# A change to a kernel

A Trainium2 kernel in raw Bass. Each change is traced through the code before it is run; then its result is given, and at the end why.

## The inputs

From the reference program:

~~~python
D_MODEL = 2048
BATCH = 1
SEQ = 256
DEPTH = 1
MIX_WIDTH = D_MODEL
DIFF_WIDTH = MIX_WIDTH // 2
MLA_WIDTH = MIX_WIDTH - DIFF_WIDTH
DH_DIFF = 64
DV_DIFF = 2 * DH_DIFF
H_DIFF = DIFF_WIDTH // DV_DIFF
QK_NOPE = 128
QK_ROPE = 64
QK_HEAD = QK_NOPE + QK_ROPE
V_MLA = 128
H_MLA = MLA_WIDTH // V_MLA
Q_LORA = 512
KV_LORA = 256
ROPE_THETA = 10000.0
D_FF = ((8 * D_MODEL + 3 * 256 - 1) // (3 * 256)) * 256
REL_BUCKETS = 32
REL_MAX_DIST = 128
Q_BLOCK = 128
EPS = 1e-6
Q_DIFF_COLS = H_DIFF * 2 * DH_DIFF
K_DIFF_COLS = H_DIFF * 2 * DH_DIFF
V_DIFF_COLS = H_DIFF * DV_DIFF
IN_COLS = Q_DIFF_COLS + K_DIFF_COLS + V_DIFF_COLS + Q_LORA + KV_LORA + QK_ROPE
CONV_WIDTH = D_MODEL // 2
CONV_K = 3
HEAD_DIM = 128
ATTN_WIDTH = D_MODEL // 2
N_HEADS = ATTN_WIDTH // HEAD_DIM
D_FF_2 = 4 * D_MODEL
BLOCK_Q = 128
SPLIT_SIZES = (CONV_WIDTH, CONV_WIDTH, CONV_WIDTH,
               ATTN_WIDTH, ATTN_WIDTH, ATTN_WIDTH,
               N_HEADS, D_MODEL, D_MODEL)
def setup_inputs(seed=0):
    out = dict(first_inputs(seed))
    for name, value in second_inputs(seed + 1).items():
        if name != "x":
            out[name + "_2"] = value
    return out
def setup_inputs(seed=0):
    import zlib
    import numpy as np
    out = dict(_drawn_inputs(seed))
    spreads = {}
    factors = {'g_norm1': 8.0,
     'g_q_diff': 8.0,
     'g_k_diff': 8.0,
     'lambda_vecs': 8.0,
     'g_subln': 8.0,
     'g_q_a': 8.0,
     'g_kv_a': 8.0,
     'g_q_mla': 8.0,
     'g_k_mla': 8.0,
     'g_norm2': 6.931,
     'g_mix_2': 3.077,
     'b_gate_2': 8.0,
     'g_mlp_2': 15.387,
     'g_final_2': 7.314,
     'b_f_2': 4.275}
    for name, (base, spread) in spreads.items():
        noise = np.random.default_rng([zlib.crc32(name.encode()), seed]).standard_normal(out[name].shape)
        drawn = base * np.exp(spread * noise) if base else spread * noise
        out[name] = __import__('jax').numpy.asarray(drawn.astype(out[name].dtype))
    for name, factor in factors.items():
        out[name] = (out[name] * factor).astype(out[name].dtype)
    return out
~~~

## The kernel

This version passes the check below. Parts that the changes do not touch are left out, as marked.

~~~python
import concourse.bass as bass
from concourse import mybir
from contextlib import ExitStack, contextmanager
import math
import numpy as np
F32 = mybir.dt.float32
F32R = mybir.dt.float32r
ACT = mybir.ActivationFunctionType
ALU = mybir.AluOpType
AX = mybir.AxisListType
P = 128
S = 256
TT = S // P
D = 2048
DC = D // P
NW = 512
UC = 2
DU = 2
RAW = 4
# ... lines 20 to 24 left out
F2 = 8192
# ... lines 26 to 48 left out
KV_PAIR = (0, 1, 2, 1)
# ... lines 50 to 54 left out
GAPS = [0] * 12 + [2 * ((i + 1) * 24 // 39 - i * 24 // 39) for i in range(38)] + [0] * 3 + [2]
LAST_OUT = 2 * len(GAPS) - 1
ORDER = "".join("w" + "a" * g for g in GAPS)
# ... lines 58 to 60 left out
LOADS_W = [k for k, c in enumerate(ORDER) if c == "w"]
# ... lines 62 to 65 left out
GROUPS = PROLOGUE + [(kind, 8 * pair, 8) for kind, pair in ((3, 0), (4, 0), (3, 1), (2, 0), (2, 1), (4, 1))]
LOAD_OF = [(g, r) for g, (kind, k0, n) in enumerate(GROUPS) for r in range(n)]
WIDE = len(LOAD_OF)
GT2 = PARTS.index("gt2")
# ... lines 70 to 99 stand in the diff
    if a < WIDE:
        return [LOAD_OF[a][0]] if last_of_group(a) else []
    return [len(GROUPS) + (a - WIDE) // 4] if a % 4 == 3 else []
# ... lines 103 to 125 left out
        after = [0, 1] if v == 0 else [v // DU + 1]
# ... lines 127 to 143 left out
def pieces_of(n_):
    kind, k0, n = GROUPS[n_]
# ... lines 146 to 149 left out
class Ledger:
# ... lines 151 to 153 left out
        self.per = {}
    def next(self, kind):
        self.n[kind] = self.n.get(kind, 0) + 1
        return self.value(kind, self.n[kind])
    def value(self, kind, n, times=1):
        if self.i is None or not self.per.get(kind, 0):
            return n
        return n + self.i * (times * self.per[kind])
# ... lines 162 to 165 left out
        before = dict(self.n)
        self.i, self.per = i, {"load": per.get("split", 0) // DU, **per}
# ... lines 168 to 173 left out
def build(nc, A, out, scr_bias, scr_x):
    ctx = ExitStack()
    with ctx:
        def sb(name, shape, dt=F32, c=ctx):
            return c.enter_context(nc.sbuf_tensor(name, shape, dt))
        def sem(name):
            return ctx.enter_context(nc.semaphore(name))
# ... lines 181 to 187 left out
        mixT_hi = sb("mixT_hi", [P, DC, S], F32R)
        mixT_lo = sb("mixT_lo", [P, DC, S], F32R)
        with ExitStack() as c1:
            actT_hi = sb("actT_hi", [P, DC, S], F32R, c1)
            actT_lo = sb("actT_lo", [P, DC, S], F32R, c1)
        with ExitStack() as c1:
            q_nope = sb("q_nope", [P, H, S], F32, c1)
            k_nope = sb("k_nope", [P, H, S], F32, c1)
            q_rope = sb("q_rope", [P, H // 2, S], F32, c1)
            k_rope = sb("k_rope", [P, H // 2, S], F32, c1)
            v_mla = sb("v_mla", [P, TT, H * P], F32, c1)
# ... lines 199 to 204 stand in the diff
        tsum = sb("tsum", [P, 2, UC * NW])
        tmp = tsum[:, 0, :].rearrange("p (a n) -> p a n", a=2)
        probs = tsum[:, 1, :].rearrange("p (a s) -> p a s", a=4)
# ... lines 208 to 213 left out
        pairT = att[:, 0:2 * S].rearrange("p (c s) -> p c s", c=2)
        mixed = att[:, 2 * S:4 * S].rearrange("p (n s) -> p n s", n=4)
# ... lines 216 to 228 left out
        half = sb("half", [P, 16])
# ... lines 230 to 257 left out
        r_mix, r_mix2, r_mlp = kpe[:, 0, 0:TT], kpe[:, 0, TT:2 * TT], kpe[:, 1, 0:TT]
# ... lines 259 to 261 left out
        early = [early_mix[:, 0, :], early_mix[:, 1, :], wide[:, 0, :], wide[:, 1, :]]
        qT = x_res[:, 0, :].rearrange("p (h s) -> p h s", h=H)
        kT = x_res[:, 1, :].rearrange("p (h s) -> p h s", h=H)
# ... lines 265 to 270 stand in the diff
        lgt2 = acc[2][:, :, 0:S]
        attT3 = att[:, 2 * S:2 * S + 3 * P]
        raw_in = [sem(f"raw_in{i}") for i in range(RAW)]
        early_in = [sem(f"early_in{i}") for i in range(PRO_RING)]
        hi_ready = sem("hi_ready")
        lo_ready = sem("lo_ready")
# ... lines 277 to 283 left out
        tmp_ready = sem("tmp_ready")
        tmp_used = sem("tmp_used")
        stg_ready = sem("stg_ready")
        act_ready = sem("act_ready")
# ... lines 288 to 299 left out
        dch = sem("dch")
# ... lines 301 to 350 left out
        y_scaled = sem("y_scaled")
        y_out = sem("y_out")
        mixed_ready = sem("mixed_ready")
# ... lines 354 to 359 stand in the diff
                    -1: [("qkN", 2), ("v", 4)], 0: [("qkT", 2)], 7: [("qk", 1)], 9: [("qkN", 1)], 11: [("qkT", 1)],
                    15: [("qk", 3)], 17: [("qkN", 3)], 19: [("qkT", 3)], 23: [("v", 5)]}.get(v, [])
            w = v - 24
# ... lines 363 to 385 left out
        def heads_at(u, exp_lag=0):
            todo = []
            order = (("haE", 1), ("ha", 0)) if exp_lag else (("ha", 0), ("haE", 0))
            for s, lag in (("hT", 3), ("ho", 4), ("haW", 1 + exp_lag)) + order:
                if u >= lag and (u - lag) % 2 == 0 and (u - lag) // 2 < H:
# ... lines 391 to 397 stand in the diff
        def _(pe):
            L = Ledger()
            def wait_bank():
# ... lines 401 to 403 left out
                if before:
                    pe.wait_ge(bank_free[b], before if L.i is None else before + L.i * (L.per["bank"] // 2))
                return b, before + 1
            def taken(fill):
                pe.wait_ge(bank_free[fill[0]], fill[1])
            def unit(p, act, k0, first, last, width=NW, todo=()):
                u = L.n.get("unit", 0)
                if first:
                    m = L.n.get(("acc", p), 0)
                    L.next(("acc", p))
                    if m:
                        pe.wait_ge(acc_free[p], L.value(("acc", p), m))
                pe.wait_ge(lo_ready, L.next("unit"))
# ... lines 417 to 427 left out
            def part_sums(a):
# ... lines 429 to 437 left out
                if a < LEAD:
                    dst = acc[2][:, g, :]
                begins, ends = (r == 0, r == n_ - 1) if a < NPRO else (a % 2 == 0, a % 2 == 1)
                if a >= LEAD:
                    if begins:
                        opened[:] = wait_bank()
                    dst = bank[opened[0]]
# ... lines 445 to 453 left out
            def part_columns(n_):
                wide_ = n_ < len(GROUPS) and GROUPS[n_][2] == 8
                pe.wait_ge(part_ready, L.value("groups", sums_of(n_), 4))
                b, _ = wait_bank()
# ... lines 458 to 465 left out
            def part_row(n_):
                pe.wait_ge(part_ready, L.value("groups", sums_of(n_), 4))
                for j in range(2):
                    b, _ = wait_bank()
# ... lines 470 to 485 left out
            def turn(src_of, n):
                b, m = wait_bank()
                for j in range(n):
                    ins = pe.transpose(bank[b][:, j * P:(j + 1) * P], src_of(j), ident)
                ins.then_inc(bank_full[b], 1)
                return b, m
# ... lines 492 to 502 left out
            def group(p, act, chunks, k0=0, width=NW, at=None, ready=None):
                for j in range(chunks // UC):
                    if ready:
                        ready(j)
                    unit(p, act, k0 + UC * j, j == 0, j == chunks // UC - 1, width)
                    if at and j in at:
                        at[j]()
# ... lines 510 to 513 left out
            def loop(count, per, body):
                with pe.Fori(0, count) as i:
                    with L.turns(i, count, per):
                        body(i)
# ... lines 518 to 637 left out
            for w in range(24, 28):
                if w == 24:
                    pe.wait_ge(tmp_used, L.n["tmp"])
                p, pair = w % 2, KV_PAIR[w - 24]
# ... lines 642 to 669 left out
            def group_by_halves(p, act, k0, n):
                u0, m = L.n["unit"], L.n[("acc", p)]
                L.next(("acc", p))
                pe.wait_ge(acc_free[p], m)
                for t in range(TT):
                    for j in range(n):
                        if t == 0:
                            pe.wait_ge(lo_ready, L.next("unit"))
                        for c in range(UC):
                            for s, (x, w) in enumerate(((0, w_hi), (0, w_lo), (1, w_hi))):
                                ins = pe.matmul(acc[p][:, t, :], act[x][:, k0 + UC * j + c, t * P:(t + 1) * P],
                                                w[:, (u0 + j) % SPL, c * NW:(c + 1) * NW],
                                                start=j == 0 and c == 0 and s == 0,
                                                stop=j == n - 1 and c == UC - 1 and s == 2)
                        if t == 1:
                            ins.then_inc(unit_used, 1)
                    if t == 0:
                        ins.then_inc(half_summed, 1)
# ... lines 688 to 693 left out
            def turn_stage(i=None):
                for k in range(0, 4, 2):
                    turn(lambda j: stg[:, (j % 2) * NW + (k + j // 2) * P:(j % 2) * NW + (k + j // 2 + 1) * P], 4)
            def down(extra, at=None, k0=0, accs=(0, 1)):
                for g in range(4):
                    if g == 0 and extra:
                        extra()
                    group(accs[g % 2], MIXT, 4, k0=k0, at=at(g) if at else None)
            def acc_taken(p):
                m = L.n[("acc", p)]
                L.next(("acc", p))
                pe.wait_ge(acc_free[p], L.value(("acc", p), m))
# ... lines 706 to 709 left out
                return ins
            def next_slot():
# ... lines 712 to 723 stand in the diff
                        acc_taken(0)
                    u = next_slot()
                    product(acc[2][:, 0, :], tok(k0, 0), u, 0, first, last)
                    product(acc[0][:, 0, :], tok(k1, 0), u, 1, first, False).then_inc(unit_used, 1)
                    u = next_slot()
                    product(acc[2][:, 1, :], x6, u, 0, first, last)
                    product(acc[0][:, 1, :], tok(k1, 1), u, 1, first, False).then_inc(unit_used, 1)
                    if first:
                        b7, _ = wait_bank()
                        b5, _ = wait_bank()
# ... lines 734 to 737 left out
                    product(bank[b5][:, :], x5, u, 0, first, last).then_inc(unit_used, 1)
# ... lines 739 to 757 left out
            def split_taken():
                n0 = L.n["bank"] - 2
                def f():
                    for n_ in (n0, n0 + 1):
                        m = n_ // 2 + 1
                        pe.wait_ge(bank_free[n_ % 2], m if L.i is None else m + L.i * (L.per["bank"] // 2))
# ... lines 764 to 766 left out
            pe.wait_ge(stg_ready, L.next("stg"))
            turn_stage()
            def ffn1(i):
                taken_ = split_taken()
                group(0, ACTT, DC)
                group(1, ACTT, DC)
                down(taken_)
                pe.wait_ge(stg_ready, L.next("stg"))
                turn_stage()
            turn_ = {"unit": 24, ("acc", 0): 3, ("acc", 1): 3, "stg": 1}
            loop(3, {**turn_, "bank": 4, "groups": 1, "load": 16}, ffn1)
# ... lines 778 to 784 stand in the diff
            loop(S_TURNS - 1, {"unit": S_SLOTS, ("acc", 0): 1, ("acc", 1): 3, ("acc", 2): 3, "stg": 1, "bank": 4}, ffn1s)
            ffn1s(None)
            taken_ = split_taken()
            group(0, ACTT, DC)
            group(1, ACTT, DC)
            def last_hidden():
                pe.wait_ge(stg_ready, L.next("stg"))
# ... lines 792 to 796 left out
            def halfT(k, what):
                src = (sq, stg)[what]
                if k == 0:
                    if what == 0:
                        pe.wait_ge(stg_ready, L.next("stg"))
                    else:
                        pe.wait_ge(act_ready, L.next("act"))
# ... lines 804 to 816 left out
            def copyT(g):
                pe.wait_ge(act_ready, L.next("act"))
# ... lines 819 to 899 left out
            for p in range(2):
                group(p, MIXT, DC, at={3: lambda p=p: x_group(10 + p)})
            ready = normed_ready()
            group(2, ACTT, DC, at={1: lambda: x_group(12)}, ready=ready)
# ... lines 904 to 929 stand in the diff
            def load(view, i=None, per=0, width=NW, kind="w"):
                k = n[0]
# ... lines 932 to 935 left out
                if before:
                    count = before.count(before[-1])
                    each = 1 if before[-1] == "a" else DU
# ... lines 939 to 945 stand in the diff
                        sem_, m = even_used, count // 2 + 1
                    else:
                        sem_, m = bank_full[odd_bank[a][0]], odd_bank[a][1]
                    sp.wait_ge(sem_, m if i is None or not step else i * step + m)
                kc = view.shape[1]
                dst = raw[:, k % RAW, :].rearrange("p (k n) -> p k n", k=kc)[:, :, 0:width]
                sp.dma_start(dst, view).then_inc(raw_in[k % RAW], 16)
# ... lines 953 to 960 left out
            def columns_of(a):
                kind, k0, n_ = GROUPS[LOAD_OF[a][0]]
# ... lines 963 to 987 left out
            def group(w, row, rows_, col, width=NW, i=None, per=0):
                for r in range(row, row + rows_, 4 * P):
                    load(w[r:r + 4 * P, bass.ds(col, width)].rearrange("(k p) n -> p k n", p=P), i, per, width)
            def loop(count, per, body):
                start = n[0]
                with sp.Fori(0, count) as i:
                    body(i)
                assert n[0] - start == per and per % RAW == 0
                n[0] += (count - 1) * per
            def pairs(w, row, rows_):
                per = rows_ // (4 * P) * 2
# ... lines 999 to 1025 left out
            def down(w, row, i=None, per=0):
                for g in range(4):
                    load(w[bass.ds(row, 4 * P), g * NW:(g + 1) * NW].rearrange("(k p) n -> p k n", p=P), i, per)
# ... lines 1029 to 1048 left out
            def gates(i):
                for g in range(2):
# ... lines 1051 to 1057 left out
                    group(A["w_in_2"], 0, D, gcol, i=i, per=8)
            sp.wait_ge(attw_ready, 3 * H)
            gates(None)
# ... lines 1061 to 1071 stand in the diff
                    sp.wait_ge(done, 2 * t + n_)
                    sp.dma_start(out[0, t * P:(t + 1) * P, g * NW:(g + 1) * NW], x_res[:, t, g * NW:(g + 1) * NW]) \
                        .then_inc(y_out, 16)
            sp.wait_ge(y_out, 16 * 4 * TT)
        @block.scalar
        def _(act):
            L = Ledger()
            def link(ins):
                ins.then_inc(ach, 1)
                act.wait_ge(ach, L.next("ach"))
            def split():
                u = L.n.get("split", 0)
# ... lines 1084 to 1090 stand in the diff
                else:
                    ld = LOADS_W[slot[1]]
                    act.wait_ge(raw_in[ld % RAW], L.landed(ld))
                if u >= SPL:
                    act.wait_ge(unit_used, L.value("split", u - SPL + 1))
                if slot[0] == "sums":
                    act.activation(w_hi[:, u % SPL, :], tsum[:, slot[1], :], ACT.Copy).then_inc(hi_ready, 1)
# ... lines 1098 to 1113 left out
            def units(n, at=None):
                for j in range(n):
                    unit()
                    if at and j in at:
                        at[j]()
            def sum_ready(ago=0):
                act.wait_ge(unit_used, L.value("unit", L.n["unit"] - ago))
            def next_bank():
                m = L.n.get("bank", 0)
                L.next("bank")
                b = m % 2
                act.wait_ge(bank_full[b], m // 2 + 1 if L.i is None else m // 2 + 1 + L.i * (L.per["bank"] // 2))
                return b
            def skip_banks(n):
                L.n["bank"] = L.n.get("bank", 0) + n
            def bank_to(dst, n=NW, shape=None, weight=None):
# ... lines 1130 to 1133 left out
                scale = 1.0 if weight is None else cols2[:, ROWS2[weight][0]:ROWS2[weight][0] + 1]
# ... lines 1135 to 1143 left out
            def scaled(pair, scale, bias=None, func=None):
# ... lines 1145 to 1148 left out
                half_ = (L.n["tmp"] - 1) % 2
# ... lines 1150 to 1152 left out
                for c in range(2):
                    k = 2 * pair + c
                    if bias is None:
                        ins = act.activation(tmp[:, half_, c * S:(c + 1) * S], bank[b][:, c * S:(c + 1) * S], ACT.Copy,
                                             scale=scale[:, k:k + 1])
# ... lines 1158 to 1177 left out
            def loop(count, per, body):
                with act.Fori(0, count) as i:
                    with L.turns(i, count, per):
                        body(i)
# ... lines 1182 to 1282 left out
            def dc(h):
                b = next_bank()
                before_sums()
                for t in range(TT):
                    ins = act.activation(sq[:, t * P:(t + 1) * P], bank[b][:, t * P:(t + 1) * P], ACT.Square,
                                         scale=rr[:, t:t + 1], accum_out=ss[:, t:t + 1])
# ... lines 1289 to 1346 left out
            def silu_gate(first=False):
                sum_ready()
                if not first:
                    act.wait_ge(stg_ready, L.value("stg", L.n["stg"]))
                act.activation(sq, acc[0][:, :, :].rearrange("p t n -> p (t n)"), ACT.Silu).then_inc(act_ready, 1)
            def hidden_hi(k0=0):
                for k in (k0, k0 + 2):
                    bank_hi_to(mixT_hi[:, k:k + 2, :].rearrange("p k s -> p (k s)"))
# ... lines 1355 to 1359 left out
            def ffn1(i):
                units(24, {7: silu_gate})
                L.next("stg")
                hidden_hi()
# ... lines 1364 to 1371 stand in the diff
                act.wait_ge(gate_summed, L.next("gate"))
                act.activation(sq, sq, ACT.Silu).then_inc(act_ready, 1)
            def ffn1s(i):
                skip_banks(2)
                units(S_SLOTS, {6 * S_STEPS - 5: save_first, 6 * S_STEPS: silu_sum})
                L.next("stg")
                hidden_hi()
# ... lines 1379 to 1388 left out
            def stage(p, scale, ff=ACT.Copy):
# ... lines 1390 to 1392 left out
                ins.then_inc(act_ready, 1)
# ... lines 1394 to 1415 left out
            def qk2_out(g):
                dst = (qT, kT)[g // 2]
# ... lines 1418 to 1467 left out
            def gates(i):
                for p in range(2):
                    units(8)
                    act.wait_ge(gb_used, i * 2 + (p + 1))
                    act.activation(stg, stg, ACT.Sigmoid).then_inc(act_ready, 1)
# ... lines 1473 to 1476 left out
            for g in range(4):
                units(8, {3: lambda g=g: merged_hi(g - 1)} if g else None)
                act.wait_ge(gb_used, 4 + g + 1)
                act.activation(stg, stg, ACT.Sigmoid).then_inc(act_ready, 1)
            for g in range(4):
                units(8, {1: lambda g=g: group_sums(g - 1), 3: lambda g=g: x_scaled(g - 1, "gmlp")} if g else
                      {1: lambda: merged_hi(3)})
            def relu_stage():
# ... lines 1485 to 1500 stand in the diff
                return act.activation(sq[:, t * NW:(t + 1) * NW], x_res[:, t, 3 * NW:D], ACT.Square,
                                      accum_out=ssx[:, t, 3:4])
# ... lines 1503 to 1506 left out
            for t in range(TT):
                r = L.n["rstd"] + t
                act.wait_ge(rstd_ready, r)
                for g in range(2):
                    act.activation(x_res[:, t, g * NW:(g + 1) * NW], x_res[:, t, g * NW:(g + 1) * NW], ACT.Copy,
                                   scale=rstd[:, r % 2, 0:1]).then_inc(y_scaled, 1)
        @block.gpsimd
        def _(pool):
            made = {"r": 0, "c": 0}
            def link(ins):
                made["c"] += 1
                ins.then_inc(pch, 1)
                pool.wait_ge(pch, made["c"])
            def inv_rms(width, n):
# ... lines 1521 to 1524 left out
                slot = rstd[:, r % 2, 0:n]
                link(pool.tensor_scalar(slot, ss[:, 0:n], 1.0 / width, EPS, ALU.mult, ALU.add))
                pool.tensor_tensor(slot, slot, half[:, 0:n], ALU.pow).then_inc(rstd_ready, 1)
            pool.memset(half[:, :], -0.5).then_inc(const_set, 1)
# ... lines 1529 to 1566 left out
            pool.dma_start(x_res[:, :, :], A["x"][0, :, :].rearrange("(t p) n -> p t n", p=P)).then_inc(xb_in, 16)
# ... lines 1568 to 1572 left out
            pool.dma_start(scr_x, x_res[:, :, :].rearrange("p t n -> p (t n)")).then_inc(x_saved, 16)
# ... lines 1574 to 1576 left out
            pool.dma_start(x_res[:, :, :].rearrange("p t n -> p (t n)"), scr_x).then_inc(xb_in, 16)
# ... lines 1578 to 1582 left out
        def _(dve):
            L = Ledger()
            def link(ins):
                ins.then_inc(dch, 1)
                dve.wait_ge(dch, L.next("dch"))
            def split():
# ... lines 1589 to 1598 stand in the diff
                elif slot[0] == "quarter":
                    n = NW
                    src = raw[:, LOADS_W[slot[1]] % RAW, slot[2] * NW:(slot[2] + 1) * NW]
                else:
                    src = raw[:, LOADS_W[slot[1]] % RAW, slot[2] * 1024:(slot[2] + 1) * 1024]
                dve.wait_ge(hi_ready, L.next("split"))
                dve.tensor_tensor(w_lo[:, u % SPL, 0:n], src, w_hi[:, u % SPL, 0:n].bitcast(F32),
                                  ALU.subtract).then_inc(lo_ready, 1)
            def sums(gate, up):
# ... lines 1608 to 1610 left out
                dve.wait_ge(raw_in[gate % RAW], L.landed(gate))
                dve.wait_ge(raw_in[up % RAW], L.landed(up))
# ... lines 1613 to 1666 left out
            def part_columns(n_):
                b = next_bank()
                kind, k0, width = GROUPS[n_]
# ... lines 1670 to 1672 left out
                dst, sums, bias = mcol[:, kind, at_(0)], bank[b][:, 0:width], cols[:, at_(rows_[name][0])]
# ... lines 1674 to 1685 left out
            def part_row(n_):
                for j in range(2):
                    b = next_bank()
                    if n_ < len(GROUPS):
                        dve.wait_ge(gt1_bias, 16)
                        at_ = GROUPS[n_][1] * P + j * NW
                        dst, sums = grow[:, at_:at_ + NW], bank[b][:, :]
                    else:
                        dve.wait_ge(gt2_bias, 16)
                        at_ = (n_ - len(GROUPS)) * NW + j * S
                        dst, sums = grow[:, bass.ds(at_ if L.i is None else L.i * NW + at_, S)], bank[b][:, 0:S]
                    link(dve.tensor_tensor(dst, sums, dst, ALU.add))
                    dve.sem_inc(bank_free[b], 1)
            def units(n, at=None):
                for j in range(n):
                    unit()
                    if at and j in at:
                        at[j]()
            def sum_ready():
                dve.wait_ge(unit_used, L.value("unit", L.n["unit"]))
            def free(p):
                dve.sem_inc(acc_free[p], 1)
            def next_bank():
                m = L.n.get("bank", 0)
                L.next("bank")
                b = m % 2
                dve.wait_ge(bank_full[b], m // 2 + 1 if L.i is None else m // 2 + 1 + L.i * (L.per["bank"] // 2))
                return b
            def see_banks(n):
                for _ in range(n):
                    next_bank()
            def bank_lo_to(lo, hi, n=NW):
# ... lines 1718 to 1727 stand in the diff
                dve.tensor_tensor(lo, src, hi.bitcast(F32), ALU.subtract).then_inc(tmp_used, 1)
            def split_tmp_to(T, k):
                split_tmp(T[0][:, k:k + 2, :].rearrange("p k s -> p (k s)"),
                          T[1][:, k:k + 2, :].rearrange("p k s -> p (k s)"))
# ... lines 1732 to 1737 left out
            ACTT, MIXT = (actT_hi, actT_lo), (mixT_hi, mixT_lo)
# ... lines 1739 to 1755 left out
            def x_split(T, g):
                for k in (4 * g, 4 * g + 2):
                    split_tmp_to(T, k)
            def keep_inv_rms(dst, squared=None):
                r = x_inv_rms()
                link(dve.tensor_copy(dst, r[:, 0:TT]))
                inv_rms_used()
                if squared is not None:
                    link(dve.tensor_tensor(squared, dst, dst, ALU.mult))
                dve.sem_inc(r_kept, 1)
# ... lines 1766 to 1779 left out
            def loop(count, per, body):
                with dve.Fori(0, count) as i:
                    with L.turns(i, count, per):
                        body(i)
# ... lines 1784 to 2023 left out
            def hidden():
                sum_ready()
                dve.tensor_tensor(stg, sq, acc[1][:, :, :].rearrange("p t n -> p (t n)"), ALU.mult) \
                    .then_inc(stg_ready, 1)
                dve.wait_ge(stg_ready, L.next("stg"))
                free(1)
            def gate_taken():
                dve.wait_ge(act_ready, L.next("act"))
                free(0)
            def hidden_lo(k0=0):
                for k in (k0, k0 + 2):
                    bank_lo_to(mixT_lo[:, k:k + 2, :].rearrange("p k s -> p (k s)"),
                               mixT_hi[:, k:k + 2, :].rearrange("p k s -> p (k s)"))
            def add_down(dst, g, p=None):
                p = g % 2 if p is None else p
                sum_ready()
# ... lines 2040 to 2046 stand in the diff
                link(dve.tensor_tensor(pairT, actT_hi[:, k0:k0 + 2, :].bitcast(F32),
                                       actT_lo[:, k0:k0 + 2, :].bitcast(F32), ALU.add))
                dve.tensor_tensor(x7, a11, a21, ALU.subtract)
                link(dve.tensor_tensor(x5, a22, a21, ALU.subtract))
# ... lines 2051 to 2063 stand in the diff
                units(16, {8: gate_taken})
                hidden()
                for g in range(4):
                    units(2)
                    add_down(wide, g)
# ... lines 2069 to 2075 stand in the diff
                dve.wait_ge(first_saved, L.next("first"))
                link(dve.tensor_tensor(halves[0], halves[2], acc[2][:, 1, :], ALU.add))
                free(2)
            def third_sums():
# ... lines 2080 to 2082 left out
                b5 = next_bank()
                dve.tensor_tensor(halves[0], halves[0], bank[b5][:, :], ALU.add)
                link(dve.tensor_tensor(halves[1], halves[3], bank[b5][:, :], ALU.add))
# ... lines 2086 to 2092 stand in the diff
                dve.tensor_tensor(sq, sq, acc[0][:, :, :].rearrange("p t n -> p (t n)"), ALU.add) \
                    .then_inc(gate_summed, 1)
                dve.wait_ge(gate_summed, L.next("gate"))
                free(0)
            def hidden_product():
# ... lines 2098 to 2106 stand in the diff
                    if g == 0:
# ... lines 2108 to 2114 stand in the diff
                for t in range(TT):
                    ins = dve.tensor_tensor(wide[:, t, cols], src[:, t, :], grow[:, cols], ALU.mult)
# ... lines 2117 to 2137 left out
            def conv_prod(p):
                sum_ready()
                dve.tensor_tensor(sq, stg, acc[p][:, :, :].rearrange("p t n -> p (t n)"), ALU.mult) \
                    .then_inc(stg_ready, 1)
                dve.wait_ge(stg_ready, L.next("stg"))
                free(p)
            def freed(p):
                dve.wait_ge(act_ready, L.next("act"))
                free(p)
            def conv(s, k):
# ... lines 2148 to 2163 left out
                k0 = 4 * s + 2 * k
                hi = mixT_hi[:, k0:k0 + 2, :].rearrange("p k s -> p (k s)")
                lo = mixT_lo[:, k0:k0 + 2, :].rearrange("p k s -> p (k s)")
# ... lines 2167 to 2256 left out
            def gate(p, n_):
# ... lines 2258 to 2266 left out
                dve.wait_ge(act_ready, L.next("act"))
# ... lines 2268 to 2275 left out
            def merged_lo(g):
                for k in (4 * g, 4 * g + 2):
                    bank_lo_to(mixT_lo[:, k:k + 2, :].rearrange("p k s -> p (k s)"),
                               mixT_hi[:, k:k + 2, :].rearrange("p k s -> p (k s)"))
            for g in range(4):
# ... lines 2281 to 2283 left out
                link(dve.tensor_tensor(s3, s3, x_res[:, :, cols], ALU.mult))
                if g == 3:
                    dve.sem_inc(facc_done, 1)
# ... lines 2287 to 2318 stand in the diff
                cols = slice(g * NW, (g + 1) * NW)
                for t in range(TT):
                    ins = dve.tensor_tensor(x_res[:, t, cols], x_res[:, t, cols], grow[:, cols], ALU.mult)
# ... lines 2322 to 2335 left out
            def scale_last(t, r):
                dve.scalar_tensor_tensor(out=x_res[:, t, 3 * NW:D], in0=x_res[:, t, 3 * NW:D], scalar=r[:, 0:1],
                                         in1=grow[:, 3 * NW:D], op0=ALU.mult, op1=ALU.mult).then_inc(y_ready, 1)
# ... lines 2339 to 2393 left out
~~~

## The check

Each version is built for the chip and then run in the instruction-level simulator with its race detector on. The run must end, and the outputs must be finite and agree with the reference within bounds. A version can fail by a data race, a semaphore race, a deadlock, NaN or inf, wrong values, a read of memory that it has not written, or a refusal by the build. The simulator fills memory that was never written with NaN and refuses most reads of bytes that still belong to an earlier tile.

## Change 1, to the kernel above

~~~diff
--- before.py
+++ after.py
@@ -70,30 +70,26 @@
 assert WIDE == 80 and sum(n for _, _, n in PROLOGUE) == NPRO
 S_TURNS = 5
 S_STEPS = 4
-S_LOAD = len(GAPS) + 8 + 4 * 12
-S_SLOT = DU * S_LOAD
 S_SLOTS = 6 * S_STEPS + 8
-def slot_of(u):
-    if S_SLOT <= u < S_SLOT + S_TURNS * S_SLOTS:
-        turn_, r = divmod(u - S_SLOT, S_SLOTS)
-        first = S_LOAD + 12 * turn_
-        if r < 6 * S_STEPS:
-            j, q = divmod(r, 6)
-            gate, up = first + 2 * j, first + 2 * j + 1
-            return (("pair", gate, 1, up), ("sums", 1), ("sums", 0), ("quarter", up, 3), ("half", up, 0),
-                    ("half", gate, 0))[q]
-        return ("half", first + 8 + (r - 6 * S_STEPS) // DU, (r - 6 * S_STEPS) % DU)
-    if u >= S_SLOT:
-        u -= S_TURNS * (S_SLOTS - 12 * DU)
-    return ("half", u // DU, u % DU)
-def split_by(w):
-    if S_LOAD <= w < S_LOAD + 12 * S_TURNS:
-        turn_, r = divmod(w - S_LOAD, 12)
-        at = S_SLOT + S_SLOTS * turn_
-        if r < 2 * S_STEPS:
-            return at + 6 * (r // 2) + (6, 5)[r % 2]
-        return at + 6 * S_STEPS + DU * (r - 2 * S_STEPS + 1)
-    return DU * (w + 1) + (S_TURNS * (S_SLOTS - 12 * DU) if w >= S_LOAD else 0)
+F2_PAIRS = F2 // NW // 2 - 1
+F2_LOAD = len(LOADS_W) - 8 * (F2 // NW)
+S_LOADS = [len(GAPS) + 8 + 4 * 12 + 12 * t for t in range(S_TURNS)]
+S_LOADS += [F2_LOAD + 4] + [F2_LOAD + 16 + 16 * q for q in range(F2_PAIRS - 1)]
+def slots():
+    slots_, split_by, w = [], {}, 0
+    while w < len(LOADS_W):
+        if w not in S_LOADS:
+            slots_ += [("half", w, 0), ("half", w, 1)]
+            split_by[w] = len(slots_)
+            w += 1
+            continue
+        for _ in range(S_STEPS):
+            slots_ += [("pair", w, 1, w + 1), ("sums", 1), ("sums", 0), ("quarter", w + 1, 3), ("half", w + 1, 0),
+                       ("half", w, 0)]
+            split_by[w], split_by[w + 1] = len(slots_), len(slots_) - 1
+            w += 2
+    return slots_, split_by
+SLOTS, SPLIT_BY = slots()
 def last_of_group(a):
     return LOAD_OF[a][1] == GROUPS[LOAD_OF[a][0]][2] - 1
 def completed(a):
@@ -199,6 +195,8 @@
         sb("stretch", [P, 2 * DC * S])
         x_res = sb("x_res", [P, TT, D])
         v_tok = sb("v_tok", [P, TT, H * P])
+        with ExitStack() as c1:
+            mixes_wide = sb("mixes_wide", [P, 2, D], F32R, c1)
         wide = sb("wide", [P, TT, D])
         work = sb("work", [P, 2, TT * NW])
         stg, sq = work[:, 0, :], work[:, 1, :]
@@ -265,6 +263,10 @@
         biasW = wide[:, :, :].rearrange("p t n -> p (t n)")[:, 0:H * 384]
         biasE = biasW.rearrange("p (h m) -> p h m", h=H)
         grow = v_tok[:, :, :].rearrange("p t n -> p (t n)")
+        def mixes1(half_, m, n=1):
+            return (mixT_hi, mixT_lo)[half_][:, 8:16, :].rearrange("p k s -> p (k s)")[:, m * P:(m + n) * P]
+        def mixes2(half_, m, n=1):
+            return mixes_wide[:, half_, m * P:(m + n) * P]
         acc = [ctx.enter_context(nc.psum_tensor(f"acc{i}", [P, TT, NW], F32)) for i in range(3)]
         bank = [ctx.enter_context(nc.psum_tensor(f"bank{i}", [P, NW], F32)) for i in range(2)]
         lgt = acc[2][:, :, :].rearrange("p b (t s) -> p (b t) s", t=2)
@@ -354,6 +356,7 @@
         sums_ready = sem("sums_ready")
         first_saved = sem("first_saved")
         gate_summed = sem("gate_summed")
+        up_summed = sem("up_summed")
         def window(v):
             todo = {-7: [("mirror", 0)], -6: [("mirror", 1)], -5: [("qk", 0), ("mirror", 2)], -4: [("mirror", 3)],
                     -3: [("mirror", 4), ("qkN", 0), ("qk", 2)], -2: [("mirror", 5), ("qkT", 0)],
@@ -391,7 +394,7 @@
                     todo.append((s, (u - lag) // 2))
             return todo
         conv_cols = [base * 1024 + half_ * NW for half_ in range(2) for base in (1, 2, 0)]
-        UNITS = DU * len(LOADS_W) + S_TURNS * (S_SLOTS - 12 * DU)
+        UNITS = len(SLOTS)
         block = ctx.enter_context(nc.Block())
         odd_bank = {}
         @block.tensor
@@ -712,12 +715,11 @@
                 u = L.n["unit"]
                 pe.wait_ge(lo_ready, L.next("unit"))
                 return u
-            def strassen(n_):
+            def strassen(mixes):
                 tok = lambda k, t: [a[:, k, t * P:(t + 1) * P] for a in ACTT]
                 for j in range(S_STEPS):
                     k0, k1 = 4 * j + 2, 4 * j + 3
-                    x5, x7, x6, x3 = [[a[:, 8 + 2 * j + n // 2, (n % 2) * P:(n % 2 + 1) * P] for a in MIXT]
-                                      for n in range(4)]
+                    x5, x7, x6, x3 = [[mixes(half_, 4 * j + n) for half_ in range(2)] for n in range(4)]
                     first, last = j == 0, j == S_STEPS - 1
                     if first:
                         acc_taken(2)
@@ -778,7 +780,7 @@
             ffn1(None)
             pe.wait_ge(mixed_ready, S_STEPS)
             def ffn1s(i):
-                strassen(i)
+                strassen(mixes1)
                 down(None, accs=(2, 1))
                 pe.wait_ge(stg_ready, L.next("stg"))
                 turn_stage()
@@ -904,26 +906,33 @@
             pe.wait_ge(act_ready, L.next("act"))
             turn_stage()
             L.n["tmp"] += 2
-            def squared_ready():
-                pe.wait_ge(tmp_used, L.value("tmp", L.n["tmp"]))
-            def ffn2(i):
-                group(2, ACTT, DC)
-                down(squared_ready)
+            def stage_turns(src):
                 pe.wait_ge(act_ready, L.next("act"))
-                turn_stage()
-                L.n["tmp"] += 2
-            loop(F2 // NW - 2, {"unit": 16, ("acc", 0): 2, ("acc", 1): 2, ("acc", 2): 1, "bank": 2, "act": 1,
-                                "tmp": 2}, ffn2)
+                for k in range(0, 4, 2):
+                    hidden_fills.append(turn(lambda j: src[:, (j % 2) * NW + (k + j // 2) * P:
+                                                           (j % 2) * NW + (k + j // 2 + 1) * P], 4))
+            def down_pair(n, k0, stages_, accs):
+                for f in hidden_fills[-4:]:
+                    taken(f)
+                for g in range(4):
+                    group(accs[g % 2], MIXT, n, k0=k0, at={n // UC - 1: lambda g=g: stage_turns(stages_[g])}
+                          if g in stages_ else None)
+            hidden_fills = []
+            pe.wait_ge(mixed_ready, 2 * S_STEPS)
+            for q in range(F2_PAIRS):
+                strassen(mixes2)
+                if q == 0:
+                    pe.wait_ge(tmp_used, L.n["tmp"])
+                    down_pair(4, 0, {2: stg, 3: sq}, (2, 1))
+                else:
+                    down_pair(8, 8 * (q % 2), {1: stg, 2: sq}, (2, 1))
             group(2, ACTT, DC)
-            def last_squared():
-                pe.wait_ge(act_ready, L.next("act"))
-                turn_stage()
-            down(squared_ready, at=lambda g: {1: last_squared} if g == 1 else None)
-            L.n["tmp"] += 2
-            squared_ready()
+            down_pair(8, 8 * (F2_PAIRS % 2), {1: stg}, (0, 1))
+            for f in hidden_fills[-2:]:
+                taken(f)
             for g in range(3):
-                group(g % 2, MIXT, 4, k0=4)
-            group_by_halves(1, MIXT, 4, 2)
+                group(g % 2, MIXT, 4)
+            group_by_halves(1, MIXT, 0, 2)
         @block.sync
         def _(sp):
             n = [0]
@@ -939,7 +948,7 @@
                     step = each * ORDER[k:k + per].count(before[-1])
                     a = NPRO + count - 1
                     if before[-1] == "w":
-                        sem_, m = lo_ready, split_by(count - 1)
+                        sem_, m = lo_ready, SPLIT_BY[count - 1]
                     elif a >= WIDE:
                         sem_, m = part_ready, sums_by(a)
                     elif a % 2 == 0:
@@ -1061,11 +1070,20 @@
             loop(3, 8, gates)
             loop(4, 4, lambda i: group(A["w_mix_out_2"], 0, D, i * NW, i=i, per=4))
             group(A["w_ff1_2"], 0, D, 0)
-            def ffn2(i):
-                group(A["w_ff1_2"], 0, D, i * NW + NW, i=i, per=8)
-                down(A["w_ff2_2"], i * NW, i, 8)
-            loop(F2 // NW - 1, 8, ffn2)
-            down(A["w_ff2_2"], F2 - NW)
+            def down_of(blocks):
+                for g in range(4):
+                    for block_ in blocks:
+                        load(A["w_ff2_2"][block_ * NW:(block_ + 1) * NW, g * NW:(g + 1) * NW]
+                             .rearrange("(k p) n -> p k n", p=P))
+            for q in range(F2_PAIRS):
+                for r in range(0, D, 4 * P):
+                    for block_ in (2 * q + 1, 2 * q + 2):
+                        load(A["w_ff1_2"][r:r + 4 * P, block_ * NW:(block_ + 1) * NW]
+                             .rearrange("(k p) n -> p k n", p=P))
+                down_of((2 * q - 1, 2 * q) if q else (0,))
+            group(A["w_ff1_2"], 0, D, F2 - NW)
+            down_of((2 * F2_PAIRS - 1, 2 * F2_PAIRS))
+            down_of((2 * F2_PAIRS + 1,))
             assert n[0] == len(ORDER)
             for t in range(TT):
                 for done, n_, g in ((y_scaled, 1, 0), (y_ready, 1, 3), (y_scaled, 2, 1), (y_ready, 2, 2)):
@@ -1084,7 +1102,7 @@
                 if u >= UNITS:
                     return
                 L.next("split")
-                slot = slot_of(u)
+                slot = SLOTS[u]
                 if slot[0] == "sums":
                     if slot[1] == 1:
                         act.wait_ge(sums_ready, L.next("sums"))
@@ -1364,8 +1382,9 @@
             turn_ = {"unit": 24, "split": 24, "stg": 1, "bank_hi": 2}
             loop(3, {**turn_, "bank": 4, "load": 16}, ffn1)
             ffn1(None)
-            def save_first():
-                act.wait_ge(stg_ready, L.value("stg", L.n["stg"]))
+            def save_first(read=True):
+                if read:
+                    act.wait_ge(stg_ready, L.value("stg", L.n["stg"]))
                 act.wait_ge(unit_used, L.value("unit", L.n["unit"] - 1))
                 act.activation(sq[:, 0:NW], acc[2][:, 0, :], ACT.Copy).then_inc(first_saved, 1)
             def silu_sum():
@@ -1485,16 +1504,37 @@
                 stage(2, r_mlp, ACT.Relu)
             def hidden_sq():
                 for k in range(2):
-                    scaled(k, None, func=ACT.Square)
+                    b = next_bank()
+                    L.next("tmp")
+                    act.activation(mixed.rearrange("p n s -> p (n s)") if k else pairT.rearrange("p c s -> p (c s)"),
+                                   bank[b][:, :], ACT.Square).then_inc(tmp_ready, 1)
+            def relu_square(dst, src):
+                for t in range(TT):
+                    ins = act.activation(dst[:, t * NW:(t + 1) * NW], src[:, t * NW:(t + 1) * NW], ACT.Relu,
+                                         scale=r_mlp[:, t:t + 1])
+                link(ins)
+                act.activation(dst, dst, ACT.Square).then_inc(act_ready, 1)
+            def up_stage():
+                act.wait_ge(up_summed, L.next("up"))
+                relu_square(stg, stg)
+            def gate_stage():
+                act.wait_ge(gate_summed, L.next("gate"))
+                relu_square(sq, sq)
+            def last_stage():
+                sum_ready()
+                relu_square(stg, acc[2][:, :, :].rearrange("p t n -> p (t n)"))
             units(8, {0: lambda: group_sums(3), 1: lambda: x_scaled(3, "gmlp")})
             act.wait_ge(r_kept, 2)
             relu_stage()
             hidden_sq()
-            def ffn2(i):
-                units(16, {7: relu_stage})
-                hidden_sq()
-            loop(F2 // NW - 2, {"unit": 16, "split": 16, "bank": 2, "tmp": 2}, ffn2)
-            units(16, {7: relu_stage, 12: hidden_sq})
+            L.n["up"] = S_TURNS
+            for q in range(F2_PAIRS):
+                skip_banks(2)
+                k0, at, n = 8 * ((q + 1) % 2), 6 * S_STEPS, 4 if q else 2
+                units(at + 4 * n, {at - 5: lambda: save_first(False), at - 1: up_stage, at + 1: gate_stage,
+                                   at + (2 * n if q else 3 * n) - 1: lambda: hidden_hi(k0 + 4),
+                                   at + (3 * n if q else 4 * n) - 1: lambda: hidden_hi(k0)})
+            units(8 + 16, {7: last_stage, 16: lambda: hidden_hi(0)})
             for g in range(4):
                 units(2, {0: lambda g=g: group_sums(g - 1)} if g else None)
             def square_of_half(t):
@@ -1589,10 +1629,10 @@
                 u = L.n.get("split", 0)
                 if u >= UNITS:
                     return
-                slot = slot_of(u)
+                slot = SLOTS[u]
                 n = UC * NW
                 if slot[0] == "pair":
-                    dve.wait_ge(lo_ready, L.value("split", u - 3))
+                    dve.wait_ge(lo_ready, L.value("split", u - 1))
                     sums(LOADS_W[slot[1]], LOADS_W[slot[3]])
                 if slot[0] == "sums":
                     src = tsum[:, slot[1], :]
@@ -1718,10 +1758,11 @@
                 b = next_bank()
                 dve.wait_ge(bank_hi, L.next("bank_hi"))
                 dve.tensor_tensor(lo, bank[b][:, 0:n], hi.bitcast(F32), ALU.subtract).then_inc(bank_free[b], 1)
-            def split_tmp(hi, lo):
+            def split_tmp(hi, lo, src=None):
                 b = next_bank()
                 dve.wait_ge(tmp_ready, L.next("tmp"))
-                src = tmp[:, (L.n["tmp"] - 1) % 2, :]
+                if src is None:
+                    src = tmp[:, (L.n["tmp"] - 1) % 2, :]
                 dve.sem_inc(bank_free[b], 1)
                 ins = dve.tensor_copy(hi, src)
                 link(ins)
@@ -2040,7 +2081,7 @@
                 link(dve.tensor_tensor(dst[:, :, g * NW:(g + 1) * NW], dst[:, :, g * NW:(g + 1) * NW],
                                        acc[p][:, :, :], ALU.add))
                 free(p)
-            def mix_pair(j):
+            def mix_pair(j, mixes):
                 k0 = 4 * j + 2
                 x5, x7, x6, x3 = (mixed[:, n, :] for n in range(4))
                 a11, a12, a21, a22 = (pairT[:, c, t * P:(t + 1) * P] for t in range(TT) for c in range(2))
@@ -2051,13 +2092,11 @@
                 link(dve.scalar_tensor_tensor(out=x6, in0=x5, scalar=-1.0, in1=a11, op0=ALU.mult, op1=ALU.subtract))
                 link(dve.tensor_tensor(x3, x6, a12, ALU.add))
                 src = mixed.rearrange("p n s -> p (n s)")
-                hi = mixT_hi[:, 8 + 2 * j:10 + 2 * j, :].rearrange("p k s -> p (k s)")
-                lo = mixT_lo[:, 8 + 2 * j:10 + 2 * j, :].rearrange("p k s -> p (k s)")
+                hi, lo = (mixes(half_, 4 * j, 4) for half_ in range(2))
                 link(dve.tensor_copy(hi, src))
                 dve.tensor_tensor(lo, src, hi.bitcast(F32), ALU.subtract).then_inc(mixed_ready, 1)
             units(16, {**{j: lambda j=j: split_tmp_to(ACTT, 2 * j + 4) for j in range(6)}, 8: gate_taken,
-                       9: lambda: link(dve.memset(wide[:, :, :], 0.0)),
-                       **{(7, 10, 12, 14)[j]: lambda j=j: mix_pair(j) for j in range(S_STEPS)}})
+                       9: lambda: link(dve.memset(wide[:, :, :], 0.0))})
             hidden()
             hidden_lo()
             def ffn1(i):
@@ -2069,7 +2108,14 @@
                 hidden_lo()
             turn_ = {"unit": 24, "split": 24, "act": 1, "stg": 1, "bank_hi": 2}
             loop(3, {**turn_, "bank": 4, "load": 16, "groups": 1, "dch": 4 + 2 + 12}, ffn1)
-            ffn1(None)
+            units(16, {8: gate_taken, **{10 + 2 * j: lambda j=j: mix_pair(j, mixes1) for j in range(3)}})
+            hidden()
+            for g in range(4):
+                units(2)
+                add_down(wide, g)
+                if g == 0:
+                    mix_pair(3, mixes1)
+            hidden_lo()
             halves = [v[:, t * NW:(t + 1) * NW] for v in (stg, sq) for t in range(TT)]
             def second_sum():
                 sum_ready()
@@ -2086,7 +2132,9 @@
                 dve.sem_inc(bank_free[b5], 1)
             def up_sum():
                 sum_ready()
-                link(dve.tensor_tensor(stg, acc[1][:, :, :].rearrange("p t n -> p (t n)"), stg, ALU.subtract))
+                dve.tensor_tensor(stg, acc[1][:, :, :].rearrange("p t n -> p (t n)"), stg, ALU.subtract) \
+                    .then_inc(up_summed, 1)
+                dve.wait_ge(up_summed, L.next("up"))
                 free(1)
             def gate_sum():
                 sum_ready()
@@ -2098,9 +2146,11 @@
                 dve.wait_ge(act_ready, L.next("act"))
                 dve.tensor_tensor(stg, sq, stg, ALU.mult).then_inc(stg_ready, 1)
                 L.next("stg")
-            def ffn1s(i):
+            def strassen():
                 at = 6 * S_STEPS
                 units(at, {at - 5: second_sum, at - 4: third_sums, at - 2: up_sum, at - 1: gate_sum})
+            def ffn1s(i):
+                strassen()
                 for g in range(4):
                     units(2)
                     add_down(wide, g, (2, 1)[g % 2])
@@ -2108,7 +2158,7 @@
                         hidden_product()
                 hidden_lo()
             loop(S_TURNS - 1, {"unit": S_SLOTS, "split": S_SLOTS, "load": 12, "act": 1, "stg": 1, "bank_hi": 2, "bank": 4,
-                               "dch": 4 + 4 + 2 * S_STEPS, "first": 1, "gate": 1}, ffn1s)
+                               "dch": 4 + 3 + 2 * S_STEPS, "first": 1, "gate": 1, "up": 1}, ffn1s)
             ffn1s(None)
             def add_gated(g, src):
                 cols = slice(g * NW, (g + 1) * NW)
@@ -2287,32 +2337,34 @@
                 link(dve.tensor_tensor(wide[:, :, cols], wide[:, :, cols], s3, ALU.add))
                 dve.sem_inc(merged_ready, 1)
             for g in range(4):
-                units(8, {3: lambda g=g: x_split(ACTT, g - 1)} if g else {1: lambda: merged_lo(3)})
+                units(8, {3: lambda g=g: x_split(ACTT, g - 1), 6: lambda g=g: mix_pair(g - 1, mixes2)} if g else
+                      {1: lambda: merged_lo(3)})
                 if g == 0:
                     dve.wait_ge(xb_in, 32)
                 add_down(x_res, g)
                 group_ready()
-            def hidden_sq(k0=0):
-                for k in (k0, k0 + 2):
-                    split_tmp_to(MIXT, k)
-            units(8, {1: lambda: [x_split(ACTT, 3), keep_inv_rms(r_mlp)]})
+            units(8, {1: lambda: [x_split(ACTT, 3), keep_inv_rms(r_mlp)], 3: lambda: mix_pair(3, mixes2)})
             freed(2)
-            hidden_sq()
-            def ffn2(i):
-                units(8)
-                freed(2)
+            for k, src in enumerate((pairT.rearrange("p c s -> p (c s)"), mixed.rearrange("p n s -> p (n s)"))):
+                split_tmp(*[m[:, 2 * k:2 * k + 2, :].rearrange("p k s -> p (k s)") for m in MIXT], src)
+            for q in range(F2_PAIRS):
+                strassen()
+                k0 = 8 * ((q + 1) % 2)
+                L.n["act"] += 2
                 for g in range(4):
-                    units(2)
-                    add_down(x_res, g)
-                hidden_sq()
-            loop(F2 // NW - 2, {"unit": 16, "split": 16, "act": 1, "dch": 6, "bank": 2, "tmp": 2}, ffn2)
+                    units(4 if q else 2)
+                    add_down(x_res, g, (2, 1)[g % 2])
+                    if g == (1 if q else 2):
+                        hidden_lo(k0 + 4)
+                    if g == (2 if q else 3):
+                        hidden_lo(k0)
             units(8)
             freed(2)
             for g in range(4):
-                units(2)
+                units(4)
                 add_down(x_res, g)
                 if g == 1:
-                    hidden_sq(4)
+                    hidden_lo()
             dve.wait_ge(gt_in, 16)
             def times_gain(g):
                 dve.wait_ge(xg_summed, L.n["xg"] - (g < 2))
~~~

### Trace

1. Inventory, in diff order.
   - `slot_of`/`split_by` become tables `SLOTS`, `SPLIT_BY`, and `S_LOADS` gains seven FFN2 pairs.
   - `mixes_wide` [P,2,D] F32R is opened and closed just before `wide`.
   - `mixes1`, `mixes2` and semaphore `up_summed` are added, and `UNITS` becomes `len(SLOTS)`.
   - PE: `strassen(mixes)`; FFN2 is unrolled with `stage_turns` and `down_pair`.
   - SP: a new FFN2 load order.
   - ACT: `save_first(read)`, `up_stage`, `gate_stage`, `last_stage`; `hidden_sq` writes `pairT`/`mixed`.
   - DVE: the "pair" wait goes from u-3 to u-1, `split_tmp` takes `src`, `mix_pair` is moved and reused for `mixes2`, `up_sum` signals, FFN2 is unrolled.

2. Load tables. `GAPS` holds 12+38+3+1 = 54 entries. FFN2 has 16 blocks × 8 loads = 128, so `F2_LOAD` is 128 from the end. SP issues 4, then 8+4 for q=0, then 8+8 six times, then 4+8+4: 4+12+96+16 = 128. Pairs start at +4, +16, +32, …, +96, which matches `S_LOADS`. For a pair, `SPLIT_BY` gives 6 slots for gate and 5 for up, as the old (6, 5) did. The counts agree.

3. Block order. Pairs q=0..6 cover blocks 1..14; block 0 is the opening group and 15 the last. q writes k0=8*((q+1)%2) and reads 8*(q%2). q=0 reads chunks 0..3 (block 0) and writes 8..15. q=1 reads 8..15 against blocks (1,2). q=6 writes 8, and the final `down_pair` reads 8*(7%2)=8. Gate (2q+1) sits in `sq` and goes to k0; up (2q+2) sits in `stg` and goes to k0+4. The weights are loaded in that same order.

4. Positions. For q>0 PE turns `stg` after the last unit of g=1; ACT calls `hidden_hi(k0+4)` at at+7 and DVE calls `hidden_lo(k0+4)` after 8 down units. The second stage is at+11 against 12 units. For q=0, n=2: at+5 and at+7 against g=2 and g=3. At the end, ACT's index 16 comes one unit after DVE's 16 units; PE has already done unit 15 and the turns, so no cycle forms.

5. Banks. Each q takes b7, b5 and four turns; ACT does `skip_banks(2)` and four reads, and DVE takes two in `third_sums` and four in `hidden_lo`. `hidden_fills[-4:]` is empty at q=0 and holds exactly the previous four later. Balanced.

6. Semaphore ledgers. `up_sum` drops one `link` and `dch` goes from 16 to 15 per turn. ACT starts `L.n["up"] = S_TURNS`, matching five unread increments. `act_ready` rises by two per q; PE waits twice and DVE adds 2. `mixed_ready` reaches 8 before the second use. The pair wait on u-1 names DVE's own earlier, already issued instructions, so it can always be met.

7. `stg`/`sq` reuse. Does `save_first(False)` overwrite `sq` while it is being read? The last reader is PE's turn, earlier in PE order than the unit waited for. The Trainium skill's TensorE page says matmuls complete in program order, so `unit_used` covers it. `stg` in `second_sum` is covered in the same way.

8. `mixes_wide` over `wide`. Both are 16 KiB per partition at the same position. `wide` was last read by the merge transposes; `merged_lo(3)` at g=0 has consumed their banks, and `mix_pair(0, mixes2)` comes in g=1. Nothing printed later reads `wide`. Closed.

9. `pairT` handed to ACT. `mix_pair(3, mixes2)` runs after index 3 of the last `units(8)`; ACT's `hidden_sq` overwrites `pairT` after the relu stage, which needs unit 7. With a split lead of up to 3, slot 7's `lo_ready` is issued after `mix_pair(3)`, so the chain covers it. The lead and `SPL` are in lines left out; this stays unproved but plausible.

10. `mix_pair` inputs in the new place. At g=1 the dictionary has 3: `x_split(ACTT, 0)` and 6: `mix_pair(0, mixes2)`. `x_split` ends with `split_tmp_to(T, 2)`, whose last instruction is `dve.tensor_tensor(lo, src, hi.bitcast(F32), ALU.subtract).then_inc(tmp_used, 1)`. It writes `actT_lo[:, 2:4]`, and no DVE wait on `tmp_used` follows. `mix_pair(0)` has k0=2 and opens with a tensor_tensor reading `actT_lo[:, 2:4, :]`: exactly those bytes, the last written.

11. Is a wait between them? Units 4, 5 and 6 each run a split: `dve.wait_ge(hi_ready, ...)` and a `w_lo` subtraction, with no `link`. The `hi_ready` wait chains to ACT's `unit_used` at u-SPL+1, hence to PE and an older `lo_ready`. With lead d, the split at index 6 is slot 6+d and its chain proves slot 6+d-SPL. The first slot issued after `x_split` is 4+d. Covering it needs SPL ≤ 2. Each raw slot waits for a split still further back. ACT's double-buffered `tmp` gives no wait on the newest `tmp_used` before index 6.

12. Does queue order suffice? The Trainium skill's VectorE page states that the pipeline drain does not make a same-engine read-after-write safe. It also says one intervening DVE op removed the stale read on silicon, so hardware values would probably be right; the check is a race detector. The kernel itself orders even distant DVE pairs: the pair wait guards `tsum` against reads several instructions back. In the old schedule `mix_pair(1..3)` had the linked memset at 9 in front.

13. The other call sites. g=2 and g=3 repeat the pattern with chunks 6 and 10. The fourth call has `keep_inv_rms`, which links, between `x_split(ACTT, 3)` and the read. The `mixes1` calls sit a whole FFN turn after their writes, with links between. Only three calls are exposed.

14. Weighing. Arithmetic, order, banks and ledgers hold. The one access without a printed wait is DVE's read of `actT_lo` at g=1, met first, with g=2 and g=3 after it; the `pairT` handover is second. DVE's `unit()` body and `SPL` are not printed and could close it. The forecast is a reported data race on `actT_lo`, with moderate confidence.

Verdict before the run: it fails with a data race (chance of passing: 46 in 100).

### Result

The version failed with a data race.

~~~text
RaceCondition: Single-core race (core 0)
READ(actT_lo) without proper synchronization with prior op WRITE(actT_lo) which is DVE instruction #1448, but this READ is only synchronized with DVE instructions through #1447.
Prior Instruction I-19549 : DVE TensorTensor wait:S[dch]>=413 out=[dt.float32r@actT_lo_set+512:[[4096, 128], [1, 512]]] in=[dt.float32@tsum_set:[[2048, 128], [1, 512]], dt.float32@actT_hi_set+512:[[4096, 128], [1, 512]]] op=AluOpType.subtract  update:S[tmp_used]++1
Current Instruction I-19556 : DVE TensorTensor out=[dt.float32@att_set:[[1536, 128], [1, 512]]] in=[dt.float32@actT_hi_set+512:[[4096, 128], [1, 512]], dt.float32@actT_lo_set+512:[[4096, 128], [1, 512]]] op=AluOpType.add  update:S[dch]++1
~~~

## Trying a fix

Step 10 found this: #1448 is the `actT_lo` subtraction of `x_split`, I-19556 the opening read of `mix_pair`, covered through #1447. `mix_pair` must wait for the splits issued since, through `lo_ready`. Step 9's handover also lacks a direct wait; `mixed_ready` supplies it.

~~~diff
--- before.py
+++ after.py
@@ -1504,4 +1504,5 @@
                 stage(2, r_mlp, ACT.Relu)
             def hidden_sq():
+                act.wait_ge(mixed_ready, 2 * S_STEPS)
                 for k in range(2):
                     b = next_bank()
@@ -2083,4 +2084,5 @@
                 free(p)
             def mix_pair(j, mixes):
+                dve.wait_ge(lo_ready, L.value("split", L.n["split"]))
                 k0 = 4 * j + 2
                 x5, x7, x6, x3 = (mixed[:, n, :] for n in range(4))
~~~

The newest split at every exposed call was issued after `x_split`, so its `lo_ready` count covers the older subtraction; all counted increments are already issued, so DVE cannot block itself. ACT's wait for 8 needs `mix_pair(3, mixes2)`, which does not depend on `hidden_sq`. No space or ledger changes. The remaining risk is a later FFN2 race hidden by this one, likely around `sq`, `stg` or `wide`, where left-out lines decide. Chance of passing: 77 in 100.

The patched version passed the check.

The run confirms that the wait at the head of `mix_pair` closes the race (the patched version was not run on a chip). It orders more than needed: waiting for the newest `lo_ready` also holds the read for the later `w_lo` subtractions, where a wait on `tmp_used` would name the write itself. The wait in `hidden_sq` was not tested alone, so its need is not proven.

## Why change 1 failed

The rule, from the message, is that DVE program order alone does not order a read after a write: a wait that covers the writer or a later DVE compute instruction does, and so does an explicit drain between the two. Before the change, `mix_pair` was called only in the first FFN, where the later linked copies of `split_tmp_to` and the linked memset at 9 covered the writes that it read.

The Trainium skill's VectorE page reports that one intervening DVE op removed the stale read on trn2, so a chip would likely read correct values (not run).

The trace in hindsight. The verdict before the run was right, and for the reported cause. Steps 10 and 11 decided it, and both hold. Recounted, the load total 4+12+96+16 = 128, the `dch` drop from 16 to 15 and the bound SPL ≤ 2 hold too. Step 11 rested on the unprinted value of SPL and the `unit()` body; the message settles that doubt. Step 9 supposed a split lead of up to 3 for the `pairT` handover. The patched version adds a direct wait there, so its pass does not show whether the lead alone would have covered it. Step 8's reuse of `wide` was accepted by the check.

To carry over. When a VectorE read is placed behind a VectorE helper that writes the same buffer, find the wait that covers the helper's last instruction, or a VectorE compute instruction issued after it and before the read, or an explicit drain between the two: a link on its earlier copy does not cover the final subtract, and neither do later compute instructions that nothing waits for.
